# A change to a kernel

A Trainium2 kernel in Tile for eight cores. Each change is traced through the code before it is run; then its result is given, and at the end why.

## The inputs

From the reference program:

~~~python
D_MODEL = 2048
BATCH = 1
SEQ = 256
DEPTH = 2
CHUNK = 64
N_MIXERS = 2
HEAD_DIM = 64
N_HEADS = D_MODEL // HEAD_DIM
D_DECAY_LORA = max(32, int(round(1.8 * D_MODEL ** 0.5 / 32)) * 32)
D_AAA_LORA = max(32, int(round(1.8 * D_MODEL ** 0.5 / 32)) * 32)
D_GATE_LORA = max(32, int(round(0.6 * D_MODEL ** 0.8 / 32)) * 32)
D_FF = -(-8 * D_MODEL // (3 * 256)) * 256
Q_BLOCK = 128
RMS_EPS = 1e-6
GN_EPS = 64e-5
kernel_name = "rwkv7_fox_interleaved_hybrid"
_drawn_inputs = setup_float32
def setup_float32(seed: int = 0) -> dict:
    key = jax.random.key(0)
    ks = iter(jax.random.split(key, 40))
    D, H, N = D_MODEL, N_HEADS, HEAD_DIM
    nA = (DEPTH + N_MIXERS - 1) // N_MIXERS
    nB = DEPTH // N_MIXERS
    f32 = jnp.float32
    def nrm(shape, fan_in, scale=1.0):
        return scale * fan_in ** -0.5 * jax.random.normal(next(ks), shape, f32)
    def gain(shape):
        return 1.0 + 0.02 * jax.random.normal(next(ks), shape, f32)
    def unif(shape, lo, hi):
        return jax.random.uniform(next(ks), shape, f32, lo, hi)
    def small(shape, scale):
        return scale * jax.random.normal(next(ks), shape, f32)
    return {
        "x": jax.random.normal(next(ks), (BATCH, SEQ, D), f32),
        "a_norm_g": gain((nA, D)),
        "a_mix": unif((nA, 6, D), 0.0, 1.0),
        "a_w_rkv": nrm((nA, 3, D, D), D),
        "a_w0": unif((nA, D), -6.5, -1.5),
        "a_w1": nrm((nA, D, D_DECAY_LORA), D),
        "a_w2": nrm((nA, D_DECAY_LORA, D), D_DECAY_LORA, 0.5),
        "a_a0": small((nA, D), 0.1),
        "a_a1": nrm((nA, D, D_AAA_LORA), D),
        "a_a2": nrm((nA, D_AAA_LORA, D), D_AAA_LORA, 0.5),
        "a_g1": nrm((nA, D, D_GATE_LORA), D),
        "a_g2": nrm((nA, D_GATE_LORA, D), D_GATE_LORA),
        "a_k_k": 0.85 + small((nA, D), 0.05),
        "a_k_a": 1.0 + small((nA, D), 0.05),
        "a_r_k": small((nA, H, N), 0.1),
        "a_lnx_g": gain((nA, D)),
        "a_lnx_b": small((nA, D), 0.02),
        "a_w_o": nrm((nA, D, D), D),
        "b_norm_g": gain((nB, D)),
        "b_w_in": nrm((nB, D, 4 * D + 3 * H), D),
        "b_b_f": unif((nB, H), 1.0, 5.0),
        "b_qn_g": gain((nB, N)),
        "b_kn_g": gain((nB, N)),
        "b_on_g": gain((nB, D)),
        "b_w_o": nrm((nB, D, D), D),
        "f_norm_g": gain((DEPTH, D)),
        "f_w_gu": nrm((DEPTH, D, 2 * D_FF), D),
        "f_w_d": nrm((DEPTH, D_FF, D), D_FF),
        "final_g": gain((D,)),
    }
def setup_float32(seed=0):
    import zlib
    import numpy as np
    out = dict(_drawn_inputs(seed))
    spreads = {}
    factors = {'a_w1': 4.608,
     'a_w2': 4.52,
     'a_lnx_g': 4.463,
     'a_lnx_b': 2.922,
     'b_norm_g': 4.427,
     'b_qn_g': 8.0,
     'b_kn_g': 8.0,
     'b_on_g': 6.878,
     'f_norm_g': 2.859,
     'final_g': 2.737}
    for name, (base, spread) in spreads.items():
        noise = np.random.default_rng([zlib.crc32(name.encode()), seed]).standard_normal(out[name].shape)
        drawn = base * np.exp(spread * noise) if base else spread * noise
        out[name] = __import__('jax').numpy.asarray(drawn.astype(out[name].dtype))
    for name, factor in factors.items():
        out[name] = (out[name] * factor).astype(out[name].dtype)
    return out
def setup_inputs():
    return {k: jnp.asarray(v).astype(jnp.bfloat16) for k, v in setup_float32(0).items()}
~~~

## The kernel

This version passes the check below. Parts that the changes do not touch are left out, as marked.

~~~python
import math
import numpy as np
import ml_dtypes
import concourse.bass as bass
from concourse import mybir
F32 = mybir.dt.float32
F32R = mybir.dt.float32r
F16 = mybir.dt.float16
BF16 = mybir.dt.bfloat16
A = mybir.AluOpType
AF = mybir.ActivationFunctionType
AX = mybir.AxisListType
KAPPA = 0.5 * math.exp(-0.5)
EIGHT = ("core_a", "core_b", "hbm")
def input_shard_spec():
    e = EIGHT
    col = (None, e)
    return {
# ... lines 19 to 28 left out
        "a_w_o": (None, e, None),
# ... lines 30 to 70 left out
(I_TRI, I_SH, I_E, I_BO, I_ST, I_IN, I_P16T, I_O16, I_O32, I_P16, I_NEG, I_ONE) = range(12)
def kernel(tc, ins, outs):
    nc = tc.nc
    V, S, P, T = nc.vector, nc.scalar, nc.gpsimd, nc.tensor
    out = outs[0]
    x = ins["x"]
    f = lambda ap: ap.bitcast(F32)
    GROUPS = [list(range(8))]
    early_np, packed, cols_np, sel_np = _tables()
    c_early = nc.inline_tensor(early_np, name="c_early")
    c_packed = nc.inline_tensor(packed, name="c_packed")
    c_cols = nc.inline_tensor(cols_np, name="c_cols")
    c_sel = nc.inline_tensor(sel_np, name="c_sel")
    import contextlib
    es = contextlib.ExitStack()
    cst = es.enter_context(tc.sbuf_pool(name="cst", bufs=1))
    wring = es.enter_context(tc.sbuf_pool(name="wring", bufs=12))
# ... lines 88 to 101 stand in the diff
    gB = xin.tile([128, 2048], BF16, name="gB")
    cea = cst.tile([128, 3, 128], BF16, name="cea")
    mix96 = xin.tile([96, 128], BF16, name="mix96")
    lw = xin.tile([128, 16, 56], BF16, name="lw")
    w2a = cst.tile([97, 512], BF16, name="w2a")
    prm = cst.tile([128, 5, 256], BF16, name="prm")
    ccol = cst.tile([128, 8], F32, name="ccol")
    D(out=xt[0][:, 0:1024], in_=x[0, 0:128, 0:1024])
    S.dma_start(out=xt[0][:, 1024:2048], in_=x[0, 0:128, 1024:2048])
    for q in range(2):
        S.dma_start(out=gB[:, 1024 * q:1024 * q + 1024], in_=ins["a_norm_g"][0, 1024 * q:1024 * q + 1024].partition_broadcast(128))
    D(out=cea[:].rearrange("p a b -> p (a b)"), in_=c_early[:, :])
    D(out=mix96[:], in_=ins["a_mix"][0].rearrange("a (k c) -> (a k) c", c=128))
    D(out=xt[1][:], in_=x[0, 128:256, :])
    for nm, c0, n in (("a_w1", 0, 12), ("a_a1", 12, 12), ("a_g1", 24, 32)):
        D(out=lw[:, :, c0:c0 + n], in_=ins[nm][0].rearrange("(k p) c -> p k c", p=128))
    P.dma_start(out=ccol[:], in_=c_cols[:, :])
    P.dma_start(out=w2a[0:96, 0:256], in_=ins["a_w2"][0])
    P.dma_start(out=w2a[0:96, 256:512], in_=ins["a_a2"][0])
    P.dma_start(out=w2a[96:97, 0:256], in_=ins["a_w0"][0:1, :])
    P.dma_start(out=w2a[96:97, 256:512], in_=ins["a_a0"][0:1, :])
    for i, ap in enumerate([ins["a_k_k"][0, :], ins["a_k_a"][0, :]]):
        P.dma_start(out=prm[:, i, :], in_=ap.partition_broadcast(128))
# ... lines 125 to 127 left out
    gate = [None]
    def after(d, ins_):
        tc.add_manual_dep(d.ins, ins_.ins.name, mybir.DependencyInfo(mybir.DependencyClass.Sync, mybir.DependencyReason.DATA),
                          reason="let an exchange go first")
    def wload(parts, W=3):
        t_ = ring[0].tile([128, 2048], BF16, name="w")
        for dst, src in parts(t_):
            d = nc.sync.dma_start(out=dst, in_=src)
            if len(w_dmas) >= W:
                tc.add_manual_dep(d.ins, w_dmas[-W].ins.name,
                                  mybir.DependencyInfo(mybir.DependencyClass.Sync, mybir.DependencyReason.DATA),
                                  reason="bound the weight loads in flight")
            if gate[0] is not None:
                after(d, gate[0])
                gate[0] = None
            w_dmas.append(d)
        return t_
    def wload_cols(src2d, kh, c0, n, W=3):
        view = src2d.rearrange("(k p) c -> p k c", p=128)[:, 8 * kh:8 * kh + 8, c0 if isinstance(c0, slice) else bass.ds(c0, n)]
        t_ = wload(lambda t_: [(t_[:, 0:8 * n].rearrange("p (k c) -> p k c", k=8), view)], W=W)
        return t_[:, 0:8 * n].rearrange("p (k c) -> p k c", k=8)
# ... lines 149 to 157 left out
    cf = cst.tile([128, 4, 128], F32, name="cf")
    idh = cst.tile([128, 128], F16, name="idh")
    indr = cst.tile([128, 4], F32R, name="indr")
    selh = cst.tile([8, 512], F16, name="selh")
    kah = cst.tile([128, 256], F32, name="kah")
# ... lines 163 to 169 left out
    for hf in range(2):
        V.memset(lorT[hf][96:97, 0:2, :], 1.0)
    def consts1():
        V.tensor_copy(idh[:], cea[:, 0, :])
# ... lines 174 to 177 left out
    def consts2():
        mv = mixT[:].rearrange("p (a k) -> p a k", a=6)
        for a0, c0, n in ((3, 0, 12), (4, 12, 12), (5, 24, 32)):
            P.tensor_tensor(lws[:, :, c0:c0 + n], lw[:, :, c0:c0 + n], mv[:, a0, :].unsqueeze(2).broadcast_to([128, 16, n]), A.mult)
    def consts3():
        P.tensor_copy(cr[:, 0:2, :], cea[:, 1:3, :])
        P.tensor_copy(cf[:, 2, :], cea[:, 0, :])
    def consts4():
        P.tensor_copy(cr[:, 2:4, :], cpk[:, I_SH:I_E + 1, :])
        P.tensor_copy(cf[:, 0, :], cpk[:, I_TRI, :])
        P.tensor_copy(cf[:, 1, :], cpk[:, I_BO, :])
        P.tensor_copy(cf[:, 3, :], cpk[:, I_ONE, :])
        P.tensor_copy(indr[:], ccol[:, 4:8])
        P.tensor_scalar(kah[:], prm[:, 1, :], 0.5, 0.0, A.mult, A.add)
    def params2():
        D(out=cpk[:].rearrange("p a b -> p (a b)"), in_=c_packed[:, :])
        D(out=g2[:], in_=ins["a_g2"][0].rearrange("(k p) c -> p k c", p=128))
    def params2b():
        for i, ap in enumerate([ins["a_r_k"][0].rearrange("h n -> (h n)"), ins["a_lnx_g"][0, :], ins["a_lnx_b"][0, :]]):
            D(out=prm[:, 2 + i, :], in_=ap.partition_broadcast(128))
        for hf in range(2):
            D(out=xres[hf][:], in_=x[0, bass.ds(pid * 16 + 128 * hf, 16), :].rearrange("t (g c) -> (t g) c", g=8))
        for i, ap in enumerate([ins["f_norm_g"][0, :], ins["b_norm_g"][0, :], ins["f_norm_g"][1, :], ins["final_g"][:]]):
            src = ap.rearrange("(g c) -> g c", g=8)
            D(out=gw[:, i, :], in_=bass.AP(tensor=src.tensor, offset=src.offset, ap=[[0, 16], [256, 8], [1, 256]]))
    def params3():
        D(out=selb[:], in_=c_sel[:, :])
        D(out=fxp[:, 0, :], in_=ins["b_qn_g"][0, :].partition_broadcast(128))
        D(out=fxp[:, 1, :], in_=ins["b_kn_g"][0, :].partition_broadcast(128))
        D(out=onb[:], in_=ins["b_on_g"][0, :].partition_broadcast(128))
        D(out=bfb[:], in_=ins["b_b_f"][0, :].partition_broadcast(128))
# ... lines 209 to 213 left out
    def bc(ap, n):
        return ap.unsqueeze(2).broadcast_to([ap.shape[0], ap.shape[1], n])
    def h4(ap, n=64):
        return ap.rearrange("p (h n) -> p h n", n=n)
    def rsqrt(dst, src, n):
        P.tensor_tensor(dst, src, mhalf[:, 0:n], A.pow)
# ... lines 220 to 230 left out
    def norm_sq(hf):
        junk = xin.tile([128, 2048], F16, name="junk")
        ss2 = xin.tile([128, 2], F32, name=f"ssx{hf}")
        for q in range(2):
            sl = slice(1024 * q, 1024 * q + 1024)
            S.activation(junk[:, sl], xt[hf][:, sl], AF.Square, accum_out=ss2[:, q:q + 1])
        stat[hf]["ss2"] = ss2
    def norm_g(hf):
        xg = xin.tile([128, 2048], F16, name=f"xg{hf}")
        for q in range(2):
            sl = slice(1024 * q, 1024 * q + 1024)
            V.tensor_tensor(xg[:, sl], xt[hf][:, sl], gB[:, sl], A.mult)
        stat[hf]["xg"] = xg
    def norm_rs(hf):
        ss2 = stat[hf]["ss2"]
        ss = wk.tile([128, 1], F32, name="ss")
        V.tensor_tensor(ss[:], ss2[:, 0:1], ss2[:, 1:2], A.add)
# ... lines 248 to 256 stand in the diff
        for q in range(4):
            p = pacc([128, 4, 128])
            for k in range(4):
                T.matmul(p[:, k, :], xg[:, 512 * q + 128 * k:512 * q + 128 * k + 128], dg[:], start=True, stop=True)
            (V.tensor_copy if q % 2 and hf == 0 else S.copy)(hT[:, 4 * q:4 * q + 4, t0:t0 + 128], p[:])
    def shift(hf):
        t0 = 128 * hf
        for q in range(2):
            sl = slice(8 * q, 8 * q + 8)
            V.tensor_tensor(xx[:, sl, t0:t0 + 128], hT[:, sl, t0 + 1:t0 + 129], hT[:, sl, t0 + 2:t0 + 130], A.subtract)
    xm = [None] * 3
    def mix_tiles():
        for j in (1, 2, 0):
            xm[j] = [wring.tile([128, 2048], F16, name="w")[:].rearrange("p (k t) -> p k t", k=8) for _ in range(2)]
    def xmv(j, hf, k):
        return xm[j][k // 8][:, k % 8, 128 * hf:128 * hf + 128]
    def mix_add(j, hf):
        t0 = 128 * hf
# ... lines 275 to 282 stand in the diff
            S.activation(xm[2][k // 8][:, k % 8, :], xx[:, k, :], AF.Copy, scale=mixT[:, 32 + k:33 + k])
    def mix_r(k0, k1):
        for k in range(k0, k1):
            P.tensor_scalar(xm[0][k // 8][:, k % 8, :], xx[:, k, :], mixT[:, k:k + 1], 0.0, A.mult, A.add)
    lp = [None, None]
    lsg = [None, None]
    def lora_h(hf):
        lp[hf] = psm(hf, [128, 512])
        for k in range(16):
            T.matmul(lp[hf][:, 0:56], hview(hf, k), lw[:, k, :], start=(k == 0), stop=False)
    def lora_x(hf):
        for k in range(16):
            T.matmul(lp[hf][:, 0:56], xx[:, k, 128 * hf:128 * hf + 128], lws[:, k, :], start=False, stop=(k == 15))
    def lora_send(hf):
        cc = cc_holder["cc"]
        p = lp[hf]
        ls = wk.tile([128, 56], F16, name="ls")
        th = wk.tile([128, 32], F32, name="lth")
        S.activation(ls[:, 0:12], p[:, 0:12], AF.Tanh)
        S.activation(th[:], p[:, 24:56], AF.Tanh, scale=0.5)
        V.tensor_copy(ls[:, 12:24], p[:, 12:24])
        lsg[hf] = V.tensor_scalar(ls[:, 24:56], th[:], 0.5, 0.5, A.mult, A.add)
        s_ = nsem()
        cc.remote_dma_broadcast_einops(lab[hf][:], ls[:], remote_sem=s_, repeat="R p f -> S p R f")
        cc.wait_inc(s_, 16, acquire=[lab[hf][:]])
    st = [dict(), dict()]
    acc3 = [None] * 3
    def proj(j, hf, wr, split=False):
        if acc3[j] is None:
            acc3[j] = pacc([128, 512])
        dst = acc3[j][:, 256 * hf:256 * hf + 256]
        st[hf]["rkv"[j]] = dst
        if split:
            for k in range(16):
                T.matmul(dst, hview(hf, k), wr[j][k // 8][:, k % 8, :], start=(k == 0), stop=False)
                if k % 4 == 3:
                    yield
        for k in range(16):
            T.matmul(dst, xmv(j, hf, k), wr[j][k // 8][:, k % 8, :], start=(k == 0 and not split), stop=(k == 15))
            if k % 4 == 3:
                yield
    def mask(i, n):
        return cpk[:, i:i + 1, :].broadcast_to([128, n, 128])
    def lora2(hf, sc):
        d = st[hf]
        p = psm(hf, [128, 4, 256], F16)
        lc = wk.tile([128, 2, 8, 12], F16, name="lc")
        lg = wk.tile([128, 8, 32], F16, name="lgc")
        V.tensor_copy(lc[:], lab[hf][:, :, 0:24].rearrange("p r (j c) -> p j r c", j=2))
        P.tensor_copy(lg[:], lab[hf][:, :, 24:56])
        for q in range(2):
            T.transpose(p[0:96, q, 0:128], lc[:, q, :, :], idh[:])
        lt = lorT[hf]
        V.tensor_copy(lt[0:96, 0:2, :], p[0:96, 0:2, 0:128])
        yield
# ... lines 338 to 344 stand in the diff
        for q in range(2):
            T.transpose(p[:, 2 + q, 0:128], lg[:, 4 * q:4 * q + 4, :], idh[:])
        c = psm(hf, [128, 512])
# ... lines 348 to 356 stand in the diff
        d["e"] = e1, e2, e3
# ... lines 358 to 409 stand in the diff
        X, Xt, X2, X2t = mt("X"), mt("Xt"), mt("X2"), mt("X2t")
        At, Ta, Tb, Tm, W = mt("At"), mt("Ta"), mt("Tb"), mt("Tm"), mt("W")
        Ak, Rb, Rk = mt("Ak"), mt("Rb"), mt("Rk")
        d["At"], d["Ak"], d["Rb"], d["Rk"] = At, Ak, Rb, Rk
        G = [slice(0, 2), slice(2, 4)]
        def evac(dst, src, e):
            (V.tensor_copy if e else S.copy)(dst, src)
        def outer(l, lc_, r_, rc):
            ps = [psm(hf, [128, 2, 128]) for _ in range(2)]
            for q in range(2):
                for e in range(2):
                    o = 64 * e
                    T.matmul(ps[e][:, q, :], l[o:o + 64, q, lc_, :], r_[o:o + 64, q, rc, :], start=True, stop=True)
            return ps
        d["outer"], d["G"] = outer, G
        def grp(p_, e, lhs, rhs, extra=None):
            for i in (2 * e, 2 * e + 1):
                T.matmul(p_[:, i, :], lhs[:, i, :], rhs[:, i, :], start=True, stop=extra is None)
                if extra is not None:
                    T.matmul(p_[:, i, :], idh[:], extra[:, i, :], start=False, stop=True)
        id2 = idh[:].unsqueeze(1).broadcast_to([128, 2, 128])
# ... lines 431 to 516 stand in the diff
        if hf == 0:
            v32 = sct([128, 256], F32R, "v32")
# ... lines 519 to 549 stand in the diff
            yield
        pr = psm(hf, [128, 256])
        for h in range(4):
            sl = slice(64 * h, 64 * h + 64)
            if hf == 1:
                o = 64 * (h % 2)
                T.matmul(pr[:, sl], ar[:, h // 2, 0, :], S0bd[:, h // 2, o:o + 64], start=True, stop=False)
            T.matmul(pr[:, sl], d["Ak"][:, hx(h), :], v16[:, sl], start=(hf == 0), stop=True)
        R = sct([128, 256], F16, "R")
        S.copy(R[:], pr[:])
        yield
        pz = psm(hf, [128, 256])
        for h in range(4):
            sl = slice(64 * h, 64 * h + 64)
            T.matmul(pz[:, sl], T5[:, hx(h), :], R[:, sl], start=True, stop=True)
        U = sct([128, 256], F16, "U")
        S.copy(U[:], pz[:])
        yield
        pw = psm(hf, [128, 256])
        for h in range(4):
            sl = slice(64 * h, 64 * h + 64)
            T.matmul(pw[64:128, sl], At[0:64, hx(h), 64:128], U[0:64, sl], start=True, stop=True)
        Wz = sct([128, 256], F16, "Wz")
        S.copy(Wz[64:128, :], pw[64:128, :])
        yield
        pu = psm(hf, [128, 256])
        for h in range(4):
            sl = slice(64 * h, 64 * h + 64)
            T.matmul(pu[64:128, sl], T5[64:128, hx(h), 64:128], Wz[64:128, sl], start=True, stop=True)
        V.tensor_tensor(U[64:128, :], pu[64:128, :], U[64:128, :], A.add)
        yield
        py_ = psm(hf, [128, 256])
        for h in range(4):
            sl = slice(64 * h, 64 * h + 64)
            if hf == 1:
                o = 64 * (h % 2)
                T.matmul(py_[:, sl], ar[:, h // 2, 1, :], S0bd[:, h // 2, o:o + 64], start=True, stop=False)
# ... lines 587 to 593 stand in the diff
            pst = psm(hf, [128, 2, 128])
            for q in range(2):
# ... lines 596 to 602 stand in the diff
        lt = lorT[hf]
# ... lines 604 to 622 stand in the diff
        y_hold.append(yh)
        yield
    def state_in():
        pf = psm(1, [128, 2, 2])
        for q in range(2):
            sl = slice(128 * q, 128 * q + 128)
            T.matmul(pf[:, q, :], st[0]["th"][:, sl], indr[:, 0:2], start=True, stop=False)
            T.matmul(pf[:, q, :], st[1]["th"][:, sl], indr[:, 2:4], start=False, stop=True)
        fac = wk.tile([128, 2, 2], F32, name="fac")
        S.activation(fac[:], pf[:], AF.Exp, bias=ccol[:, 3:4], scale=-KAPPA)
        for q in range(2):
            for h2 in range(2):
                o = 64 * h2
                V.tensor_scalar(S0bd[o:o + 64, q, o:o + 64], st[0]["sraw"][o:o + 64, q, o:o + 64], fac[o:o + 64, q, 0:1], None, A.mult)
    def out_proj(hf, yh, wo):
        p = psm(hf, [128, 8, 128], F16)
        for q in range(2):
            T.transpose(p[:, q, :], yh[:, 128 * q:128 * q + 128], idh[:])
        yT = wk.tile([128, 2, 128], F16, name="yT")
        V.tensor_copy(yT[:], p[:, 0:2, :])
        for n in range(4):
            a = psm(hf, [128, 512])
            for q in range(2):
                T.matmul(a[:], yT[:, q, :], wo[q][:, 512 * n:512 * n + 512], start=(q == 0), stop=(q == 1))
            if n % 2:
                V.tensor_copy(par[hf][:, 512 * n:512 * n + 512], a[:])
            else:
                S.copy(par[hf][:, 512 * n:512 * n + 512], a[:])
# ... lines 651 to 659 left out
    def combine(hf, gi, on_pe):
        r = rsb[hf]
        xn = wk.tile([128, 256], F32, name=f"xn{hf}")
        if on_pe:
            ps1 = psm(hf, [128, 512])
            for R in range(8):
                T.matmul(ps1[:, 0:256], idh[:], r[:, R, :], start=(R == 0), stop=(R == 7))
            V.tensor_tensor(xn[:], ps1[:, 0:256], xres[hf][:], A.add)
        else:
            s1 = wk.tile([128, 4, 256], F32, name="s1", bufs=1)
            V.tensor_tensor(s1[:], r[:, 0:4, :], r[:, 4:8, :], A.add)
            V.tensor_tensor(s1[:, 0:2, :], s1[:, 0:2, :], s1[:, 2:4, :], A.add)
            V.tensor_tensor(s1[:, 0, :], s1[:, 0, :], s1[:, 1, :], A.add)
            V.tensor_tensor(xn[:], s1[:, 0, :], xres[hf][:], A.add)
        xres[hf] = xn
        sq = wk.tile([128, 256], F16, name="sqc")
        ss = wk.tile([128, 1], F32, name="ss")
        S.activation(sq[:], xn[:], AF.Square, accum_out=ss[:])
        xg = wk.tile([128, 256], F32, name="xgc")
        P.tensor_tensor(xg[:], xn[:], gw[:, gi, :], A.mult)
        yield
        p = psm(hf, [128, 512])
        T.matmul(p[:, 0:1], cf[:, 1, :], ss[:], start=True, stop=True)
        s2 = wk.tile([128, 1], F32, name="ss2")
        V.tensor_scalar(s2[:], p[:, 0:1], 1.0 / 2048, 1e-6, A.mult, A.add)
        rs = wk.tile([128, 1], F32, name="rs")
        rsqrt(rs[:], s2[:], 1)
        yield xg, rs
    def xchg(hf, gi, on_pe=False):
# ... lines 689 to 692 left out
        xg, rs = v_
        hh = wk.tile([128, 256], F16, name="hh")
        V.tensor_scalar(hh[:], xg[:], rs[:], None, A.mult)
# ... lines 696 to 709 left out
    def ffn(hf, wg, wu, acts):
        for b in range(3):
# ... lines 712 to 722 left out
            t_ = wk.tile([128, 2, 128], F32, name="tht")
# ... lines 724 to 740 left out
    def fox_proj(hf, wi, wsm, fx):
# ... lines 742 to 744 left out
        src = agb[hf][0][:].rearrange("p r (q g t) -> p q g r t", q=2, g=8)
# ... lines 746 to 789 left out
    def fox_post(hf, fx):
# ... lines 791 to 796 left out
        sq = fx.tile([128, 512], F32, name="sqf")
# ... lines 798 to 820 left out
        pt = psm(hf, [128, 8, 128], F16)
# ... lines 822 to 827 left out
    def fox_attn(hf, fx, hold):
# ... lines 829 to 846 left out
        for h2 in range(2):
            p = ps_[h2]
            nm = wk.tile([128, 2], F32, name="nm")
            V.tensor_reduce(nm[:], p[:].rearrange("p a b c -> p a (b c)"), AX.X, A.max, negate=True)
            for q in range(2):
                h = 2 * q + h2
                S.activation(pr[:, h, 0:nb, :], p[:, q, :, :], AF.Exp, bias=nm[:, q:q + 1], accum_out=rsum[:, h:h + 1])
        yield
        pt = psm(hf, [128, 4, 2, 128], F16)
        for h in range(4):
            for kb in range(nb):
                T.transpose(pt[:, h, kb, :], pr[:, h, kb, :], idh[:])
        V.tensor_copy(pTs[:, :, 0:nb, :], pt[:, :, 0:nb, :])
        yield
        po = psm(hf, [128, 256])
        for h in range(4):
            sl = slice(64 * h, 64 * h + 64)
            for kb in range(nb):
                T.matmul(po[:, sl], pTs[:, h, kb, :], st[kb]["vh"][:, sl], start=(kb == 0), stop=(kb == nb - 1))
# ... lines 866 to 868 left out
        V.tensor_tensor(h4(o[:]), h4(po[:]), bc(rl[:], 64), A.mult)
        sq = fx.tile([128, 256], F32, name="sqo")
        S.activation(sq[:], o[:], AF.Square)
        s4 = wk.tile([128, 4], F32, name="ss4")
        V.tensor_reduce(s4[:], h4(sq[:]), AX.X, A.add)
        V.tensor_scalar(s4[:], s4[:], 1.0 / 64, 1e-6, A.mult, A.add)
        r4 = wk.tile([128, 4], F32, name="rs4")
        rsqrt(r4[:], s4[:], 4)
        V.tensor_tensor(h4(o[:]), h4(o[:]), bc(r4[:], 64), A.mult)
# ... lines 878 to 881 left out
    def final(hf, on_pe=False):
# ... lines 883 to 886 left out
        xg, rs = v_
        ob = wk.tile([128, 256], BF16, name="ob")
        V.tensor_scalar(ob[:], xg[:], rs[:], None, A.mult)
# ... lines 890 to 895 left out
    def weave(main, side, pts):
        n = 0
        for _ in main:
            n += 1
            for _ in range(pts.count(n)):
                next(side, None)
        for _ in side:
            pass
    def drain(g):
        for _ in g:
            pass
    def load_gu(l):
        g_, u_ = [], []
        for c0, n in ((0, 256), (256, 256), (512, 192)):
            for lst, base in ((g_, 0), (u_, 5632)):
                lst.append([wload_cols(ins["f_w_gu"][l], kh, pid * 704 + (base + c0), n) for kh in range(2)])
        return g_, u_
    def load_wd(l):
        r = []
        for i in range(6):
            m = 128 if i < 5 else 64
            r.append(wload(lambda t_: [(t_[0:m, :], ins["f_w_d"][l, 128 * i:128 * i + m, :])]))
        return r
    shared = [b[0][:] for b in agb] + [b[:] for b in rsb] + [b[:] for b in lab]
# ... lines 920 to 984 stand in the diff
        def outs1():
# ... lines 986 to 1013 stand in the diff
        es_x.close()
        wring2 = es.enter_context(tc.sbuf_pool(name="wring2", bufs=13, reuse_waits="tile"))
        fx = es.enter_context(tc.sbuf_pool(name="fx", bufs=1, reuse_waits="tile"))
        gqk = fx.tile([128, 8, 64], F32, name="gqk")
        onh = fx.tile([128, 256], F32, name="onh")
        negh = fx.tile([128, 2, 512], F16, name="negh")
        P.memset(negh[:], 0.0)
        P.tensor_copy(selh[:], selb[:])
        for h in range(4):
            P.tensor_copy(negh[:, 0, 128 * h:128 * h + 128], cpk[:, I_NEG, :])
        for h in range(2):
            P.tensor_copy(negh[:, 1, 256 * h + 128:256 * h + 256], cpk[:, I_NEG, :])
        for h in range(4):
            P.tensor_scalar(gqk[:, h, :], fxp[:, 0, :], 0.125, 0.0, A.mult, A.add)
            P.tensor_copy(gqk[:, 4 + h, :], fxp[:, 1, :])
        P.tensor_scalar(onh[:], onb[:], 0.5, 0.0, A.mult, A.add)
# ... lines 1030 to 1032 left out
        for j in range(3):
            D(out=wsm[:, :, j, :], in_=ins["b_w_in"][0, :, :].rearrange("(k p) c -> p k c", p=128)[:, :, bass.ds(pid * 4 + (8192 + 32 * j), 4)])
        wi = [None] * 4
        for j in (1, 2, 0, 3):
            wi[j] = [wload_cols(ins["b_w_in"][0], kh, pid * 256 + 2048 * j, 256) for kh in range(2)]
# ... lines 1038 to 1045 left out
        wo2 = [wload(lambda t_, q=q: [(t_[:], ins["b_w_o"][0, 128 * q:128 * q + 128, :])]) for q in range(2)]
        oA, oB = [], []
        weave(fox_proj(1, wi, wsm, fx), chain(fox_post(0, fx), fox_attn(0, fx, oA)), [1, 3, 4, 6, 7, 8])
        wd = load_wd(1)
        drain(out_proj(0, oA[0], wo2))
        xa = xchg(0, 2, True)
        fb = chain(fox_post(1, fx), fox_attn(1, fx, oB))
        for _ in range(3):
            next(fb)
        next(xa)
        next(fb)
        drain(fb)
        drain(out_proj(1, oB[0], wo2))
        drain(xa)
# ... lines 1060 to 1065 left out
        drain(final(1, True))
        es_m.close()
    es.close()
~~~

## The check

Each version is built for the chip and then run in the instruction-level simulator with its race detector on. The run must end, and the outputs must be finite and agree with the reference within bounds. A version can fail by a data race, a semaphore race, a deadlock, NaN or inf, wrong values, a read of memory that it has not written, or a refusal by the build. The simulator fills memory that was never written with NaN and refuses most reads of bytes that still belong to an earlier tile. Tile gives a tile its slot at its first write; tiles of one tag take their slots in the order in which the code first writes them, while other ready work may be reordered; a deadlock over slots is found when the kernel is built.

## Change 1, to the kernel above

~~~diff
--- before.py
+++ after.py
@@ -88,14 +88,15 @@
     ex = es.enter_context(tc.sbuf_pool(name="ex", bufs=1))
     wk = es.enter_context(tc.sbuf_pool(name="wk", bufs=2))
     psA = es.enter_context(tc.psum_pool(name="psA", bufs=4))
-    psS = [es.enter_context(tc.psum_pool(name=f"psS{i}", bufs=2)) for i in range(2)]
+    psS = es.enter_context(tc.psum_pool(name="psS", bufs=4))
     def pacc(shape, dt=F32):
         return psA.tile(shape, dt, name="acc")
     def psm(hf, shape, dt=F32):
-        return psS[hf].tile(shape, dt, name=f"sm{hf}")
+        return psS.tile(shape, dt, name="sm")
     es_x = contextlib.ExitStack()
     mixp = es_x.enter_context(tc.sbuf_pool(name="mixp", bufs=1))
     es_in = contextlib.ExitStack()
+    sc1 = es_x.enter_context(tc.sbuf_pool(name="sc1", bufs=1))
     xin = es_in.enter_context(tc.sbuf_pool(name="xin", bufs=1))
     D = nc.sync.dma_start
     xt = [xin.tile([128, 2048], BF16, name=f"xt{hf}") for hf in range(2)]
@@ -248,9 +249,11 @@
         V.tensor_scalar(ss[:], ss[:], 1.0 / 2048, 1e-6, A.mult, A.add)
         rs = wk.tile([128, 1], F32, name="rs")
         rsqrt(rs[:], ss[:], 1)
+        yield
         dg = xin.tile([128, 128], F16, name=f"dg{hf}")
         V.tensor_scalar(dg[:], idh[:], rs[:], None, A.mult)
         stat[hf]["dg"] = dg
+        yield
     def norm_T(hf):
         xg, dg = stat[hf]["xg"], stat[hf]["dg"]
         t0 = 2 + 128 * hf
@@ -275,8 +278,8 @@
         for q in range(2):
             v_ = xm[j][q][:, :, t0:t0 + 128]
             V.tensor_tensor(v_, v_, hT[:, 8 * q:8 * q + 8, t0 + 2:t0 + 130], A.add)
-    def mix_k(hf):
-        for k in range(16):
+    def mix_k(hf, k0=0, k1=16):
+        for k in range(k0, k1):
             V.tensor_scalar(xmv(1, hf, k), xx[:, k, 128 * hf:128 * hf + 128], mixT[:, 16 + k:17 + k], None, A.mult)
     def mix_v(k0, k1):
         for k in range(k0, k1):
@@ -338,7 +341,7 @@
         z = psm(hf, [128, 512])
         T.matmul(z[:, 0:256], lt[0:97, 0, :], w2a[:, 0:256], start=True, stop=True)
         T.matmul(z[:, 256:512], lt[0:97, 1, :], w2a[:, 256:512], start=True, stop=True)
-        th = sc.tile([128, 512], F32R, name=f"th{hf}")
+        th = sc1.tile([128, 512], F32R, name=f"th{hf}")
         S.activation(th[:], z[:], AF.Tanh, scale=0.5)
         d["th"] = th
         yield
@@ -348,9 +351,9 @@
         T.matmul(c[:, 0:256], cr[:, 0, :], th[:, 0:256], start=True, stop=True)
         T.matmul(c[:, 256:512], cr[:, 1, :], th[:, 0:256], start=True, stop=True)
         S.copy(lt[:, 2:4, :], p[:, 2:4, 0:128])
-        e1 = sc.tile([128, 256], F32, name="e1")
-        e2 = sc.tile([128, 256], F32, name="e2")
-        e3 = sc.tile([128, 256], F32, name=f"e3{hf}")
+        e1 = sc1.tile([128, 256], F32, name=f"e1{hf}")
+        e2 = sc1.tile([128, 256], F32, name=f"e2{hf}")
+        e3 = sc1.tile([128, 256], F32, name=f"e3{hf}")
         S.activation(e2[:], c[:, 0:256], AF.Exp, bias=ccol[:, 1:2], scale=KAPPA)
         S.activation(e1[:], c[:, 256:512], AF.Exp, bias=ccol[:, 2:3], scale=-KAPPA)
         S.activation(e3[:], c[:, 0:256], AF.Exp, bias=ccol[:, 0:1], scale=-KAPPA)
@@ -358,52 +361,51 @@
         yield
     def scan_inv(hf, sc):
         d = st[hf]
-        sp = sc
+        sp = sc1
         def sct(shape, dt, nm):
-            return sc.tile(shape, dt, name=f"{nm}{hf}")
-        e1, e2, e3 = d["e"]
+            return sc[0].tile(shape, dt, name=f"{nm}{hf}")
         kp = d["k"]
-        tha = f(d["th"][:, 256:512])
         kk = sp.tile([128, 256], F32, name="kk")
         V.tensor_tensor(kk[:], kp, prm[:, 0, :], A.mult)
         sq = sp.tile([128, 256], F32, name="sq")
         S.activation(sq[:], kk[:], AF.Square)
-        m = sp.tile([128, 256], F32, name="m")
-        V.scalar_tensor_tensor(m[:], tha, -1.0, kah[:], A.add, A.mult)
+        yield
         ss = wk.tile([128, 4], F32, name="ss4")
         V.tensor_reduce(ss[:], h4(sq[:]), AX.X, A.add)
         V.tensor_scalar(ss[:], ss[:], 1e-24, None, A.max)
         rs = wk.tile([128, 4], F32, name="rs4")
         rsqrt(rs[:], ss[:], 4)
+        yield
+        e1, e2, e3 = d["e"]
+        tha = f(d["th"][:, 256:512])
+        m = sp.tile([128, 256], F32, name="m")
+        V.scalar_tensor_tensor(m[:], tha, -1.0, kah[:], A.add, A.mult)
+        V.tensor_tensor(h4(kk[:]), h4(kk[:]), bc(rs[:], 64), A.mult)
         k2 = sct([128, 256], F32, "k2")
         V.scalar_tensor_tensor(k2[:], m[:], 1.0, kp, A.add, A.mult)
-        kt = sct([128, 256], F32R, "kt")
-        V.tensor_tensor(kt[:], k2[:], e2[:], A.mult)
-        V.tensor_tensor(h4(kk[:]), h4(kk[:]), bc(rs[:], 64), A.mult)
+        yield
         at = sp.tile([128, 256], F32, name="at")
         V.scalar_tensor_tensor(at[:], kk[:], -1.0, e1[:], A.mult, A.mult)
         V.scalar_tensor_tensor(kk[:], tha, 1.0, kk[:], A.add, A.mult)
+        yield
         bt = sct([128, 256], F32R, "bt")
         V.scalar_tensor_tensor(bt[:], kk[:], 0.5, e2[:], A.mult, A.mult)
+        kt = sct([128, 256], F32R, "kt")
+        V.tensor_tensor(kt[:], k2[:], e2[:], A.mult)
         d["k2"], d["kt"], d["bt"] = k2, kt, bt
         yield
-        p1 = psm(hf, [128, 2, 2, 128])
+        p1 = psm(hf, [128, 2, 128])
         p2 = psm(hf, [128, 2, 128])
-        for q in range(2):
-            sl = slice(128 * q, 128 * q + 128)
-            T.transpose(p1[:, q, 1, :], f(kt[:, sl]), cf[:, 2, :])
-        for q in range(2):
-            sl = slice(128 * q, 128 * q + 128)
-            T.transpose(p2[:, q, :], at[:, sl], cf[:, 2, :])
-        for q in range(2):
-            sl = slice(128 * q, 128 * q + 128)
-            T.transpose(p1[:, q, 0, :], f(bt[:, sl]), cf[:, 2, :])
+        p3 = psm(hf, [128, 2, 128])
+        for p_, src in ((p1, at[:]), (p2, f(bt[:])), (p3, f(kt[:]))):
+            for q in range(2):
+                T.transpose(p_[:, q, :], src[:, 128 * q:128 * q + 128], cf[:, 2, :])
         ar = sct([128, 2, 2, 128], F32R, "ar")
         bk = sct([128, 2, 2, 128], F32R, "bk")
         d["ar"], d["bk"] = ar, bk
-        S.copy(ar[:, :, 0, :], p2[:])
-        S.copy(bk[:, 0], p1[:, 0])
-        V.tensor_copy(bk[:, 1], p1[:, 1])
+        S.copy(ar[:, :, 0, :], p1[:])
+        V.tensor_copy(bk[:, :, 0, :], p2[:])
+        S.copy(bk[:, :, 1, :], p3[:])
         yield
         def mt(nm):
             return sct([128, 4, 128], F16, nm)
@@ -431,86 +433,87 @@
         def both(p_, lhs, rhs, extra=None):
             grp(p_, 0, lhs, rhs, extra)
             grp(p_, 1, lhs, rhs, extra)
-        def out2(dst, p_):
-            S.copy(dst[:, 0:2, :], p_[:, 0:2, :])
-            V.tensor_copy(dst[:, 2:4, :], p_[:, 2:4, :])
+        def cpS(dst, p_):
+            S.copy(dst[:], p_[:])
+        def cpV(dst, p_):
+            V.tensor_copy(dst[:], p_[:])
         def new():
             return psm(hf, [128, 4, 128])
         ps = outer(ar, 0, bk, 0)
+        ps2 = outer(bk, 0, ar, 0)
         for e in range(2):
             V.tensor_tensor(X[:, G[e], :], ps[e][:], mask(I_P16, 2), A.mult)
-        ps = outer(bk, 0, ar, 0)
         for e in range(2):
-            V.tensor_tensor(Xt[:, G[e], :], ps[e][:], mask(I_P16T, 2), A.mult)
-        for e in range(2):
-            V.tensor_tensor(At[:, G[e], :], ps[e][:], mask(I_ST, 2), A.mult)
+            V.tensor_tensor(Xt[:, G[e], :], ps2[e][:], mask(I_P16T, 2), A.mult)
         for e in range(2):
             P.tensor_tensor(Ta[:, G[e], :], Xt[:, G[e], :], id2, A.add)
         yield
         pq, pqt = new(), new()
         both(pq, Xt, X)
         both(pqt, X, Xt)
-        out2(X2, pq)
-        out2(X2t, pqt)
+        for e in range(2):
+            V.tensor_tensor(At[:, G[e], :], ps2[e][:], mask(I_ST, 2), A.mult)
+        cpS(X2, pq)
+        cpV(X2t, pqt)
         yield
         pq, pqt = new(), new()
         both(pq, X2t, X2)
         both(pqt, X2, X2t)
-        out2(X, pq)
-        out2(Xt, pqt)
+        cpS(X, pq)
+        cpV(Xt, pqt)
         yield
         p8, pt = new(), new()
         E8 = X2t
         both(pt, X2, Ta, Ta)
-        out2(Tb, pt)
+        cpS(Tb, pt)
         both(p8, Xt, X)
-        for e in range(2):
-            V.tensor_tensor(E8[:, G[e], :], p8[:, G[e], :], id2, A.add)
+        V.tensor_tensor(E8[:], p8[:], idh[:].unsqueeze(1).broadcast_to([128, 4, 128]), A.add)
         yield
         pt = new()
         both(pt, X, Tb, Tb)
-        out2(Ta, pt)
+        cpS(Ta, pt)
         yield
         pt, pm_ = new(), new()
         both(pm_, Ta, E8)
-        out2(Tm, pm_)
         both(pt, E8, Ta)
-        out2(Tb, pt)
+        cpS(Tm, pm_)
+        cpV(Tb, pt)
         yield
         pw_ = new()
         both(pw_, At, Tm)
-        for e in range(2):
-            V.tensor_tensor(W[:, G[e], :], pw_[:, G[e], :], mask(I_O16, 2), A.mult)
+        V.tensor_tensor(W[:], pw_[:], mask(I_O16, 4), A.mult)
         yield
         pm_, pt = new(), new()
         both(pm_, Tb, W, Tm)
-        out2(X, pm_)
         both(pt, W, Tb, Tb)
-        out2(Ta, pt)
+        cpS(X, pm_)
+        cpS(Ta, pt)
         yield
         pw_ = new()
         both(pw_, At, X)
-        for e in range(2):
-            V.tensor_tensor(W[:, G[e], :], pw_[:, G[e], :], mask(I_O32, 2), A.mult)
+        V.tensor_tensor(W[:], pw_[:], mask(I_O32, 4), A.mult)
         yield
         pt = new()
         both(pt, W, Ta, Ta)
-        out2(Tb, pt)
+        cpS(Tb, pt)
         d["T5"] = Tb
         yield
     def hx(h):
         return 2 * (h % 2) + h // 2
     def scan_rv(hf, sc):
         d = st[hf]
-        sp = sc
+        sp = sc1
         def sct(shape, dt, nm):
-            return sc.tile(shape, dt, name=f"{nm}{hf}")
+            return sc[0].tile(shape, dt, name=f"{nm}{hf}")
         ar, bk, outer, G = d["ar"], d["bk"], d["outer"], d["G"]
-        rp = d["r"]
         e3 = d["e"][2]
-        ps = outer(bk, 1, ar, 0)
-        for e in range(2):
-            V.tensor_tensor(d["Ak"][:, G[e], :], ps[e][:], mask(I_ST, 2), A.mult)
+        def masked(dst, ps, m_):
+            raw = wk.tile([128, 4, 128], F32, name="raw", bufs=1)
+            for e in range(2):
+                S.copy(raw[:, G[e], :], ps[e][:])
+            P.tensor_tensor(dst[:], raw[:], mask(m_, 4), A.mult)
+        masked(d["Ak"], outer(bk, 1, ar, 0), I_ST)
+        yield
         v16 = sct([128, 256], F16, "v16")
         S.copy(v16[:], d["v"])
         d["v16"] = v16
@@ -519,31 +522,32 @@
             P.tensor_copy(v32[:], v16[:])
             d["v32"] = v32
         yield
-        rkw = sp.tile([128, 256], F32, name="sq")
+        rkw = sct([128, 256], F32, "rkw")
         P.tensor_tensor(rkw[:], d["k2"][:], prm[:, 2, :], A.mult)
-        rt = sp.tile([128, 256], F32, name="m")
+        rt = sct([128, 256], F32, "rt")
+        rp = d["r"]
         V.tensor_tensor(rt[:], rp, e3[:], A.mult)
-        V.tensor_tensor(rkw[:], rp, rkw[:], A.mult)
-        bon = wk.tile([128, 4], F32, name=f"bon{hf}")
-        V.tensor_reduce(bon[:], h4(rkw[:]), AX.X, A.add)
         p1 = psm(hf, [128, 2, 128])
         for q in range(2):
             T.transpose(p1[:, q, :], rt[:, 128 * q:128 * q + 128], cf[:, 2, :])
         S.copy(ar[:, :, 1, :], p1[:])
+        yield
+        V.tensor_tensor(rkw[:], rp, rkw[:], A.mult)
+        bon = wk.tile([128, 4], F32, name=f"bon{hf}")
+        V.tensor_reduce(bon[:], h4(rkw[:]), AX.X, A.add)
         bv = sct([128, 256], F32, "bv")
         P.tensor_tensor(h4(bv[:]), h4(v16[:]), bc(bon[:], 64), A.mult)
         P.tensor_tensor(bv[:], bv[:], prm[:, 4, :], A.add)
         d["bv"] = bv
         yield
-        for dst, c in (("Rb", 0), ("Rk", 1)):
-            ps = outer(bk, c, ar, 1)
-            for e in range(2):
-                V.tensor_tensor(d[dst][:, G[e], :], ps[e][:], mask(I_IN, 2), A.mult)
+        masked(d["Rb"], outer(bk, 0, ar, 1), I_IN)
+        yield
+        masked(d["Rk"], outer(bk, 1, ar, 1), I_IN)
         yield
     def scan_out(hf, sc, y_hold):
         d = st[hf]
         def sct(shape, dt, nm):
-            return sc.tile(shape, dt, name=f"{nm}{hf}")
+            return sc[0].tile(shape, dt, name=f"{nm}{hf}")
         ar, v16, T5, At = d["ar"], d["v16"], d["T5"], d["At"]
         if hf == 1:
             state_in()
@@ -587,7 +591,16 @@
             T.matmul(py_[:, sl], d["Rk"][:, hx(h), :], v16[:, sl], start=(hf == 0), stop=False)
             T.matmul(py_[:, sl], d["Rb"][:, hx(h), :], U[:, sl], start=False, stop=True)
         yt = sct([128, 256], F32, "k2")
-        S.copy(yt[:], py_[:])
+        bst = wk.tile([128, 4, 6], F32, name="bst")
+        mvr = wk.tile([128, 4, 2], F32, name="mvr")
+        for h in range(4):
+            V.bn_stats(bst[:, h, :], py_[:, 64 * h:64 * h + 64])
+        for h in range(4):
+            V.bn_aggr(mvr[:, h, :], bst[:, h, :])
+        vs = wk.tile([128, 4], F32, name="vs")
+        V.tensor_scalar(vs[:], mvr[:, :, 1:2].rearrange("p a b -> p (a b)"), 64e-5, None, A.add)
+        rs2 = wk.tile([128, 4], F32, name="rs4")
+        rsqrt(rs2[:], vs[:], 4)
         if hf == 0:
             U32 = sct([128, 256], F32R, "U32")
             P.tensor_copy(U32[:], U[:])
@@ -596,7 +609,7 @@
                 sl = slice(128 * q, 128 * q + 128)
                 T.matmul(pst[:, q, :], d["kt"][:, sl], d["v32"][:, sl], start=True, stop=False)
                 T.matmul(pst[:, q, :], d["bt"][:, sl], U32[:, sl], start=False, stop=True)
-            sraw = sc.tile([128, 2, 128], F32, name="sraw")
+            sraw = sc[0].tile([128, 2, 128], F32, name="sraw")
             S.copy(sraw[:], pst[:])
             d["sraw"] = sraw
         yield
@@ -604,19 +617,12 @@
         pg = psm(hf, [128, 256])
         T.matmul(pg[:], lt[:, 2, :], g2[:, 0, :], start=True, stop=False)
         T.matmul(pg[:], lt[:, 3, :], g2[:, 1, :], start=False, stop=True)
-        bst = wk.tile([128, 4, 6], F32, name="bst")
-        mvr = wk.tile([128, 4, 2], F32, name="mvr")
-        for h in range(4):
-            V.bn_stats(bst[:, h, :], yt[:, 64 * h:64 * h + 64])
-        for h in range(4):
-            V.bn_aggr(mvr[:, h, :], bst[:, h, :])
-        vs = wk.tile([128, 4], F32, name="vs")
-        V.tensor_scalar(vs[:], mvr[:, :, 1:2].rearrange("p a b -> p (a b)"), 64e-5, None, A.add)
-        rs2 = wk.tile([128, 4], F32, name="rs4")
-        rsqrt(rs2[:], vs[:], 4)
-        V.tensor_tensor(h4(yt[:]), h4(yt[:]), bc(mvr[:, :, 0:1].rearrange("p a b -> p (a b)"), 64), A.subtract)
+        nm = wk.tile([128, 4], F32, name="nmr")
+        V.scalar_tensor_tensor(nm[:], mvr[:, :, 0:1].rearrange("p a b -> p (a b)"), -1.0, rs2[:], A.mult, A.mult)
+        for h in range(4):
+            sl = slice(64 * h, 64 * h + 64)
+            S.activation(yt[:, sl], py_[:, sl], AF.Identity, bias=nm[:, h:h + 1], scale=rs2[:, h:h + 1])
         V.tensor_tensor(yt[:], yt[:], prm[:, 3, :], A.mult)
-        V.tensor_tensor(h4(yt[:]), h4(yt[:]), bc(rs2[:], 64), A.mult)
         V.tensor_tensor(yt[:], yt[:], d["bv"][:], A.add)
         yh = wk.tile([128, 256], F16, name=f"yh{hf}")
         V.tensor_tensor(yh[:], yt[:], pg[:], A.mult)
@@ -920,65 +926,58 @@
     with tc.collective(replica_groups=GROUPS, shared_outs=shared, sems=NS) as cc:
         cc_holder["cc"] = cc
         ET = mybir.EngineType
+        sc = [None]
         ALL = {ET.PE, ET.Activation, ET.DVE, ET.Pool}
         wr = [None] * 3
         wr[1] = [wload_cols(ins["a_w_rkv"][0, 1], kh, 0, 256, W=6) for kh in range(2)]
         wr[2] = [wload_cols(ins["a_w_rkv"][0, 2], kh, 0, 256, W=6) for kh in range(2)]
         mix_tiles()
         es_m = contextlib.ExitStack()
-        es_m.enter_context(tc.manual_schedule(engines=ALL))
+        es_m.enter_context(tc.manual_schedule(engines=ALL | {ET.SP}))
         V.memset(hT[:, :, 1:2], 0.0)
         consts1()
         consts3()
+        rs0, rs1 = norm_rs(0), norm_rs(1)
         norm_sq(0)
         norm_g(0)
-        norm_rs(0)
+        drain(rs0)
         norm_T(0)
         consts1b()
         norm_sq(1)
         norm_g(1)
+        next(rs1)
         shift(0)
+        lora_h(0)
+        drain(rs1)
         consts2()
-        lora_h(0)
-        norm_rs(1)
         mix_k(0)
         norm_T(1)
         lora_x(0)
-        lora_h(1)
         lora_send(0)
         gate[0] = lsg[0]
+        params2()
         wr[0] = [wload_cols(ins["a_w_rkv"][0, 0], kh, 0, 256, W=6) for kh in range(2)]
-        params2()
         params2b()
         shift(1)
         mix_v(0, 8)
+        P.tensor_scalar(kah[:], prm[:, 1, :], 0.5, 0.0, A.mult, A.add)
         mix_r(0, 8)
-        drain(proj(1, 0, wr, split=True))
-        lora_x(1)
-        mix_k(1)
-        lora_send(1)
-        gate[0] = lsg[1]
-        wo = [wload(lambda t_, q=q: [(t_[:], ins["a_w_o"][0, 128 * q:128 * q + 128, :])]) for q in range(2)]
-        params3()
-        es_in.close()
-        sc = es_x.enter_context(tc.sbuf_pool(name="sc", bufs=1, reuse_waits="tile"))
+        mix_k(1, 0, 8)
         yA, yB = [], []
         def chain(*gs):
             for g in gs:
                 for _ in g:
                     yield
         def mixq():
-            mix_v(8, 16)
+            mix_v(8, 12)
+            yield
+            mix_v(12, 16)
             yield
             mix_r(8, 16)
             yield
-            for hf in range(2):
-                for j in (2, 0):
-                    mix_add(j, hf)
-                    yield
-        def late(gf, *a):
-            for _ in gf(*a):
-                yield
+        def addq(hf):
+            mix_add(0, hf)
+            yield
         def outs0():
             yield from scan_out(0, sc, yA)
             yield from out_proj(0, yA[0], wo)
@@ -986,28 +985,56 @@
             yield from scan_out(1, sc, yB)
             yield from out_proj(1, yB[0], wo)
         streams = {
-            "A": chain(lora2(0, sc), scan_inv(0, sc)),
-            "G": chain(proj(1, 1, wr, split=True), proj(2, 0, wr), proj(0, 0, wr), proj(2, 1, wr), proj(0, 1, wr)),
+            "K": proj(1, 0, wr, split=True),
+            "l": lora2(0, sc),
+            "A": scan_inv(0, sc),
+            "G": chain(proj(1, 1, wr, split=True), proj(2, 0, wr, split=True), addq(0), proj(0, 0, wr), proj(2, 1, wr, split=True), addq(1), proj(0, 1, wr)),
             "m": mixq(),
             "r": scan_rv(0, sc),
             "o": outs0(),
-            "B": chain(lora2(1, sc), scan_inv(1, sc)),
+            "k": lora2(1, sc),
+            "B": scan_inv(1, sc),
             "q": scan_rv(1, sc),
             "p": outs1(),
             "x": xchg(0, 0, True),
+        }
+        done = {c_: 0 for c_ in streams}
+        need = {
+            ("A", 2): [("l", 3)], ("B", 0): [("G", 8)], ("B", 2): [("k", 3)],
+            ("G", 12): [("m", 2)], ("G", 16): [("m", 3)],
+            ("r", 0): [("A", 7)], ("r", 1): [("G", 16)], ("r", 2): [("G", 21)],
+            ("q", 0): [("B", 7)], ("q", 1): [("G", 29)], ("q", 2): [("G", 34)],
+            ("o", 0): [("A", 17), ("r", 2)], ("o", 4): [("r", 6)],
+            ("p", 0): [("o", 5), ("B", 17)], ("p", 1): [("q", 2)], ("p", 5): [("q", 6)],
+            ("x", 0): [("o", 12)],
         }
         def play(seq):
             for c_ in seq.replace(" ", ""):
                 if c_ == "c":
                     consts4()
                 else:
+                    for (o_, n_) in need.get((c_, done[c_]), ()):
+                        while done[o_] < n_:
+                            play(o_)
+                    done[c_] += 1
                     next(streams[c_], None)
-        play("A GG A GG A c A mm GG A G G A m")
-        play("A GG m A GG A GG r A GG r A r B A mm B A G G B A GG B A GG")
-        play("o GG B o B o B o B o B o q B q o B o q B o B o B o B")
-        play("p p x p x p x p x p x p p")
+        play("KKKK KK l KK")
+        mix_k(1, 8, 16)
+        play("l")
+        lora_h(1)
+        lora_x(1)
+        play("A")
+        lora_send(1)
+        gate[0] = lsg[1]
+        wo = [wload(lambda t_, q=q: [(t_[:], ins["a_w_o"][0, 128 * q:128 * q + 128, :])]) for q in range(2)]
+        params3()
         wg, wu = load_gu(0)
-        for c_ in "ArGmoBqpx":
+        es_in.close()
+        sc[0] = es_x.enter_context(tc.sbuf_pool(name="sc", bufs=1, reuse_waits="tile"))
+        play("A G l m GG A m m GG A A GG c A")
+        play("G A k G G A k G r A k G G A G G r A G B A G r B G A B G r A G B r A G B r A G B A B G")
+        play("o G B G o G B G o G B q o G B q G o B q B o q B o q B o q B o B o B o B")
+        for c_ in "KlAGmrokBqpx":
             drain(streams[c_])
         acts = []
         weave(ffn(0, wg, wu, acts), xchg(1, 0), [3, 5, 7, 9])
~~~

### Trace

1. Hunks in order.
 - PSUM: two `psS{i}` pools of 2 become one `psS` of 4, tag `sm`. New pool `sc1`, opened before `xin`.
 - `norm_rs` becomes a generator; `mix_k` takes a k range.
 - `th`, `e1..e3` move to `sc1`, suffixed by hf.
 - `scan_inv`: reordered, three transpose tiles `p1,p2,p3`, whole-tile evacuations, `ps2` kept over a yield.
 - `scan_rv`: `masked` through `raw`; `rkw`, `rt` get own tags.
 - `scan_out`: `bn_stats` reads `py_`; an Identity activation normalises it after a yield.
 - Driver: SP joins the manual schedule, `sc` becomes a one-element list, streams get a `need` table, `load_gu(0)` moves before `es_in.close()`.

2. PSUM total: `psA` 4 + `psS` 4 = 8 banks of 2 KiB. Every printed `psm` shape is at most 2 KiB: `[128,4,256]` F16 is 2048 bytes, `[128,4,128]` F32 is 2048. It fits.

3. Does a generator run before its inputs exist? `rs0, rs1 = norm_rs(0), norm_rs(1)` only creates them. `drain(rs0)` follows `norm_sq(0)`, and `norm_T(0)` follows that, so `stat["dg"]` exists. For hf 1, `next(rs1)` gives `rs`, and `drain(rs1)` writes `dg` before `norm_T(1)`.

4. Does `sc[0]` get used while None? Of the streams that take `sc`, only l (two trips) and A (one trip) are played before its assignment. `lora2` uses `sc1`. The first trip of `scan_inv` writes `kk` and `sq` from `sp = sc1`. `sct` is first called on trip 3 (`k2`), after the pool is open. Closed.

5. Yields: `lora2` has 3; `scan_inv` has 16; `scan_rv` has 6; a split `proj` has 8, a plain one 4. G is 8, 16, 17, 21, 29, 30, 34. `("A",2): l 3` puts `d["e"]` before its read. `("r",1): G 16` gives `d["v"]`; `("r",2): G 21` gives `d["r"]`. `("o",4): r 6` gives `Rb`, `Rk` before `py_`. The yield of `scan_out` above `pr` sits inside `if hf == 1`, so p is one trip later: `("p",5): q 6` fits. Final drains run o, B and q before p.

6. Is the value projection short of its h term? `addq` calls `mix_add(0, hf)` only, but both `proj(2, …)` are now `split=True`, adding `hview` products first. `proj(0, …)` is unsplit and follows `addq`. `("G",12): m 2` completes `mix_v` before the xm half at call 12; `("G",16): m 3` completes `mix_r` before `addq(0)`. For key, `mix_k(1,0,8)` and `mix_k(1,8,16)` precede G.

7. `first_mm` clears bits over a whole bank × quadrant (Trainium skill, PSUM). `acc3[j]` holds hf 0 and hf 1 in one bank. K's 8 trips end before G's first; trips 8–15 end before 21–28; trips 17–20 before 30–33. No group is open when the other starts.

8. Layout of `bk`: formerly index `[q, 0]` was `bt`, `[q, 1]` was `kt`. Now `bk[:, :, 0, :]` takes `p2` (bt) and `bk[:, :, 1, :]` takes `p3` (kt); `ar[:, :, 0, :]` takes `p1` (at). Same map. The algebra is kept: `kk` is scaled before `at`, and overwritten with `(tha+1)*kk` only after it.

9. `kah` is read on A's third trip, before `c` plays `consts4`. The added `P.tensor_scalar(kah[:], …)` before `mix_r(0, 8)` writes it from `prm[:, 1, :]`, loaded early. The second write in `consts4` puts the same values.

10. Slots of `sm`. A7 takes `ps` and `ps2`, 4 slots; `ps2` stays for `At`. The string gives `A k G G A`: k1 takes `p` (after an X multiply frees a `ps` slot), then A8 takes `pq` and `pqt`. Live at `pqt`: `ps2` 2, `p`, `pq` = 4, so `pqt` must wait. Is that a cycle? The release comes from `V.tensor_tensor(At…, ps2[e])`, on VectorE, ahead of `cpV(X2t, pqt)`. It needs only `outer` results and the mask, while only TensorE waits. On V before it stand the `lc` copy of k1, which reads `lab[1]`, and its `lt` copy, fed by transposes earlier on TensorE. No cycle.

11. Other held tiles. l holds `p` from l1 to l3; between are `z` and `lp[1]`, three live. k holds `p` over A8, z, r1's pair, A9: all others are released by S or V without k. B7 leaves 2; B8, whose `At` multiplies release them, comes before o1 takes `pr`. `py_` from o5 to o6 sees `pst`, B13's one, q3's one and B14's two, each released by S or V ahead of o6. For p nothing else runs.

12. `wring` with SP in code order. 12 slots: wr[1] 2, wr[2] 2, xm 6, wr[0] 2. `wo` waits for `wr[1]`, read last at G8. The 12 `load_gu(0)` tiles then take slots released at G8 (`xm[1]`), G29, G34, and the last two need `wo`, released by `out_proj(1)`. Does p need an SP load issued after those? Printed loads in its path (`cpk`, `g2`, `prm` and `wo` among them) all stand earlier. `gate[0] = lsg[1]` points at an instruction already issued. The sends of `out_proj` are left out; x, which consumes that of `out_proj(0)`, is drained after p, so p does not wait on x.

13. `scan_out`: mean and variance per 64 columns; `nm = -mean*rs2`; Identity gives `rs2*y + nm`, the same normalisation; then `prm[:,3]` and `bv`, which already has `prm[:,4]`. ScalarE and VectorE may read PSUM at fp32; scale and bias are `[128,1]` SBUF operands. `yt` shares tag `k2{hf}`; that tile's last read is `rkw` in r3, before o6. `rs4` has two buffers, and no other `rs4` is taken between o5 and o6.

14. `masked`: GpSimd cannot touch PSUM (Trainium skill, GPSIMD), and it reads only `raw` in SBUF, written by `S.copy`. `raw[:, G[e], :]` covers slots 0–1 and 2–3, all written. The mask has 4 copies. `kk`, `sq`, `m`, `at` are shared by A and B: A's last read is A6, B1 comes after A11.

15. `xin` closes after `lora_h(1)`, the last printed reader of `lw`, and `lora_x(1)`. `sc1` lies below `xin` in opening order. Growth at the scan peak is about 8 KiB per partition; the total rests on left-out lines.

16. Weighing: no printed line gives a failure. The riskiest accesses are `pqt` at A8 with five tiles wanted, closed by the `At` multiplies on VectorE, and the SP-ordered `load_gu(0)`, closed by `out_proj(1)` needing no later SP load. Later phases with the merged tag are partly left out. The forecast is a pass, with a slot deadlock as the main remaining risk.

Verdict before the run: it passes the check (chance of passing: 70 in 100).

### Result

The version deadlocked.

~~~text
concourse.bass_interp.DeadlockException: Deadlock detected!
Tile w_506 (needed by I-507, InstDMACopy from kernel.py::136) is waiting for a slot of tag 'w' (without tag= or offset=, a tile's tag is its name) of pool 'wring' (bufs=12); all of that tag's slots are held by w_191, w_193, w_197, w_199, w_350, w_352, w_489, w_491, w_498, w_500, w_502, w_504.
If the tiles on a line above must be live at the same time, raise bufs= for their tag or give some of them another tag.
Core 0, ins I-509, InstDMACopy from kernel.py::136 deadlocked waiting for instruction I-507, InstDMACopy from kernel.py::136 to start in instruction I-509
Core 0, ins I-511, InstDMACopy from kernel.py::136 deadlocked waiting for instruction I-509, InstDMACopy from kernel.py::136 to start in instruction I-511
Core 0, ins I-519, InstDMACopy from kernel.py::136 deadlocked waiting for instruction I-517, InstDMACopy from concourse/kernel
~~~

## Trying a fix

`I-507` loads the fifth tile of `load_gu(0)`. By creation order, which also numbers `params3` between `w_491` and `w_498`, the holders are `wr[2]` (`w_191`, `w_193`), `xm[2][0]` and `xm[0][0]` (`w_197`, `w_199`), `wr[0]` (`w_350`, `w_352`), `wo` (`w_489`, `w_491`) and four gate/up tiles: 12. `wr[1]` and `xm[1]` are already gone. `xm[2][1]` and `xm[0][1]` are missing: `mixq` first writes them after the moved `load_gu(0)`, so they queue behind all 12 gate/up tiles. G needs them to finish with `wr[2]` and `xm[2][0]`, hence the cycle. Step 12 counted six `xm` tiles as already written. `I-509` and `I-511` only follow `I-507` on SP; the message is cut at `I-519`. The repair puts `load_gu(0)` after trip 3 of m; after the first string is the earliest printed line boundary.

~~~diff
--- before.py
+++ after.py
@@ -1029,8 +1029,8 @@
         wo = [wload(lambda t_, q=q: [(t_[:], ins["a_w_o"][0, 128 * q:128 * q + 128, :])]) for q in range(2)]
         params3()
-        wg, wu = load_gu(0)
         es_in.close()
         sc[0] = es_x.enter_context(tc.sbuf_pool(name="sc", bufs=1, reuse_waits="tile"))
         play("A G l m GG A m m GG A A GG c A")
+        wg, wu = load_gu(0)
         play("G A k G G A k G r A k G G A G G r A G B A G r B G A B G r A G B r A G B r A G B A B G")
         play("o G B G o G B G o G B q o G B q G o B q B o q B o q B o q B o B o B o B")
~~~

The two late `xm` tiles now precede the gate/up tiles and take slots freed by G8. ScalarE and Pool may wait there, but TensorE reaches G8 through A6, whose inputs come from VectorE and from work ahead of m. Ten gate/up tiles then follow G8, G29 and G34; the last two need `wo`, released in `out_proj(1)`. A left-out SP instruction, or a second slot cycle in `sm` that the first fault hid, remains the main risk. Chance of passing: 77 in 100.

The patched version passed the check.

The run bears out that placing `load_gu(0)` after the first string removes the cycle; the patched version was not run on a chip. The patch cures the fault. It gives up issuing the gate/up loads ahead of the first string and of `es_in.close()`, while still placing them before the other two strings. Matching holders to tiles by creation order is a reading of the code that the run did not test alone. No other printed place needs mending.

## Why change 1 failed

The stated rule decides it: a tile takes its slot at its first write, and tiles of one tag are first written in code order. `mix_tiles()` writes nothing, so its place in the code reserves no slot. Before the change `load_gu(0)` stood after all the played strings, behind every write of `mixq()`, so no half still to be written could queue behind the loads.

On a chip. The build stops while the instructions are being ordered, so no program exists and nothing reaches a chip.

The trace in hindsight. Step 12 went wrong: "12 slots: wr[1] 2, wr[2] 2, xm 6, wr[0] 2. `wo` waits for `wr[1]`". It did not look for the first writes of the `xm` tiles. `mix_v(0, 8)` and `mix_r(0, 8)` index `k // 8` = 0 only; index 1 waits for `mix_v(8, 12)` and `mix_r(8, 16)`. So `wo` took the last two free slots at once, and four load tiles fitted by trip 8 of G, not two.

The step then asked only whether "p" needs a later SP load. The wait to test was the ring's own: `T.matmul(dst, xmv(j, hf, k), …)` for j = 2 and k from 8, in trip 15 of G. Counting on "G29" and "G34" was circular, since those trips come after it. In the patched version those releases do come. Step 16 named a slot deadlock as the main remaining risk, but not this wait.

To carry over. When loads into a shared tile ring are moved earlier in the code, list that tag's tiles by the line of their first write, halves written late included, and check that none needed to release a slot is first written behind the loads.
